# A change to a kernel

A Trainium2 kernel in raw Bass. Each change is traced through the code before it is run; then its result is given, and at the end why.

## The inputs

From the reference program:

~~~python
D_MODEL = 1024
BATCH = 1
SEQ = 512
DEPTH = 1
DEC_BATCH = 1
DEC_SEQ = 64
PAST_LEN = 512
CHUNK = 64
WINDOW = 128
WIN_CHUNKS = WINDOW // CHUNK
ATTN_HEADS = 8
ATTN_KV_HEADS = 2
ATTN_GROUP = ATTN_HEADS // ATTN_KV_HEADS
ATTN_HEAD_DIM = 64
RET_HEADS = 4
RET_KEY_DIM = 128
RET_VALUE_DIM = 256
RET_ROPE_BASE = 10000.0
FFN_HIDDEN = ((8 * D_MODEL + 3 * 256 - 1) // (3 * 256)) * 256
PLE_DIM = 256
NORM_EPS = 1e-6
GN_EPS = 1e-5
IN_SIZES = (ATTN_HEADS * ATTN_HEAD_DIM, ATTN_KV_HEADS * ATTN_HEAD_DIM, ATTN_KV_HEADS * ATTN_HEAD_DIM,
            RET_HEADS * RET_KEY_DIM, RET_HEADS * RET_KEY_DIM, RET_HEADS * RET_VALUE_DIM,
            RET_HEADS * RET_VALUE_DIM, D_MODEL, D_MODEL)
D_IN = sum(IN_SIZES)
kernel_name = 'swa_sink_retention_hybrid_stream_step'
_drawn_inputs = setup_inputs
def setup_inputs(seed: int = 0) -> dict:
    key = jax.random.key(seed)
    ks = jax.random.split(key, 24)
    f32 = jnp.float32
    n_win = min(WINDOW, PAST_LEN)
    def nrm(k, shape, scale):
        return jax.random.normal(k, shape, f32) * scale
    def gain(k):
        return 1.0 + nrm(k, (DEPTH, D_MODEL), 0.01)
    return {
        'x_prompt': nrm(ks[0], (BATCH, SEQ, D_MODEL), 1.0),
        'x_sample': nrm(ks[1], (DEC_BATCH, DEC_SEQ, D_MODEL), 1.0),
        'p_prompt': nrm(ks[2], (DEPTH, BATCH, SEQ, PLE_DIM), 1.0),
        'p_sample': nrm(ks[3], (DEPTH, DEC_BATCH, DEC_SEQ, PLE_DIM), 1.0),
        'cache_attn_k': nrm(ks[4], (DEPTH, DEC_BATCH, n_win, ATTN_KV_HEADS, ATTN_HEAD_DIM), 1.0),
        'cache_attn_v': nrm(ks[5], (DEPTH, DEC_BATCH, n_win, ATTN_KV_HEADS, ATTN_HEAD_DIM), 1.0),
        'state_ret': nrm(ks[6], (DEPTH, DEC_BATCH, RET_HEADS, RET_KEY_DIM, RET_VALUE_DIM), 0.5),
        'g_mix_pre': gain(ks[7]),
        'w_in': nrm(ks[8], (DEPTH, D_MODEL, D_IN), D_MODEL ** -0.5),
        'attn_sinks': nrm(ks[9], (DEPTH, ATTN_HEADS), 1.0),
        'w_branch_attn': nrm(ks[10], (DEPTH, ATTN_HEADS * ATTN_HEAD_DIM, D_MODEL), (ATTN_HEADS * ATTN_HEAD_DIM) ** -0.5),
        'w_branch_ret': nrm(ks[11], (DEPTH, RET_HEADS * RET_VALUE_DIM, D_MODEL), (RET_HEADS * RET_VALUE_DIM) ** -0.5),
        'w_out': nrm(ks[12], (DEPTH, D_MODEL, D_MODEL), D_MODEL ** -0.5),
        'g_mix_post': gain(ks[13]),
        'g_ffn_pre': gain(ks[14]),
        'w_ffn_gate': nrm(ks[15], (DEPTH, D_MODEL, FFN_HIDDEN), D_MODEL ** -0.5),
        'w_ffn_up': nrm(ks[16], (DEPTH, D_MODEL, FFN_HIDDEN), D_MODEL ** -0.5),
        'w_ffn_down': nrm(ks[17], (DEPTH, FFN_HIDDEN, D_MODEL), FFN_HIDDEN ** -0.5),
        'g_ffn_post': gain(ks[18]),
        'w_ple_proj': nrm(ks[19], (DEPTH, PLE_DIM, D_MODEL), PLE_DIM ** -0.5),
        'w_ple_gate': nrm(ks[20], (DEPTH, D_MODEL, D_MODEL), D_MODEL ** -0.5),
    }
def setup_inputs(seed=0):
    import zlib
    import numpy as np
    out = dict(_drawn_inputs(seed))
    spreads = {}
    factors = {'g_mix_pre': 3.462,
     'attn_sinks': 8.0,
     'g_mix_post': 6.909,
     'g_ffn_pre': 7.156,
     'g_ffn_post': 8.0}
    for name, (base, spread) in spreads.items():
        noise = np.random.default_rng([zlib.crc32(name.encode()), seed]).standard_normal(out[name].shape)
        drawn = base * np.exp(spread * noise) if base else spread * noise
        out[name] = __import__('jax').numpy.asarray(drawn.astype(out[name].dtype))
    for name, factor in factors.items():
        out[name] = (out[name] * factor).astype(out[name].dtype)
    return out
~~~

## The kernel

This version passes the check below. Parts that the changes do not touch are left out, as marked.

~~~python
from contextlib import ExitStack
import numpy as np
import concourse.bass as bass
from concourse import mybir
F32 = mybir.dt.float32
F32R = mybir.dt.float32r
ALU = mybir.AluOpType
ACT = mybir.ActivationFunctionType
P = 128
D = 1024
SEQ, DEC = 512, 64
ROWS = SEQ + DEC
# ... lines 13 to 17 left out
GROUP = HEADS // KV
KW = 2 * P
RH, RK, RV = 4, 128, 256
EV = RV // P
FFN = 2816
FT = FFN // P
# ... lines 24 to 87 left out
def wait(eng, sem, value):
    if not (isinstance(value, int) and value <= 0):
        eng.wait_ge(sem, value)
# ... lines 91 to 114 left out
PLAIN = 3
QUART = KD // 2 * P
HT, HP = 3, HALF // 3
PRODUCTS = 7
PLE_FIRST = 6
# ... lines 120 to 125 stand in the diff
    return len(GROUPS[n // KD])
def event_order():
    def both(kind, cs):
        return [(kind, c, h) for c in cs for h in range(2)]
    def split(kind, cs):
        return [(kind, c, h) for h in range(2) for c in cs]
    order = both("out", range(4)) + split("out", range(4, KD)) + both("ple", range(PLE_FIRST))
    order += [("ffn", n, 0) for n in range(4)] + both("ple", range(PLE_FIRST, KD))
    order += [("ffn", n, 1) for n in range(4)] + both("ffn", range(4, 2 * PLAIN))
    for g, tiles in enumerate(GROUPS):
        order += [("prod", i, t) for i in tiles if i >= PLAIN for t in range(PRODUCTS)]
# ... lines 137 to 140 left out
def use_order():
    order = [("out", c) for c in range(KD)] + [("ffn", n) for n in range(2 * PLAIN)]
    for g, tiles in enumerate(GROUPS):
        order += [("prod", i, t) for i in tiles if i >= PLAIN for t in range(PRODUCTS)]
        order += [("down", KD * g + c) for c in range(KD)]
    return order + [("gate", c) for c in range(KD)]
EVENTS = event_order()
EVENT = {e: n + 1 for n, e in enumerate(EVENTS)}
# ... lines 149 to 159 stand in the diff
                quarter[u], freed[u] = quarter[before], last_event(before)
            continue
        size = 1 if u[0] == "prod" else 2
        q += q % size
        quarter[u] = q % 8
        freed[u] = max(reader[(q + i) % 8] for i in range(size))
# ... lines 166 to 176 stand in the diff
        if u[0] == "prod" and u[2] > 1 or u[0] == "gate" and u[1] >= 4:
# ... lines 178 to 188 stand in the diff
    n = 0
    for e in EVENTS:
        if e[0] == "prod":
            b = e[2]
        else:
# ... lines 194 to 199 left out
            elif e[0] == "ple" and e[1] >= PLE_FIRST:
                b = 4 + e[2]
        bank[e], turn[e] = b, used[b]
        used[b] += 1
# ... lines 204 to 206 left out
DOWN_EVENTS = [(c - 2 * KD, h) for kind, c, h in EVENTS if kind == "down" and c >= 2 * KD]
DOWN_SQUARE = {e: n + 1 for n, e in enumerate(DOWN_EVENTS)}
# ... lines 209 to 212 left out
S_STEP = {PS1: 0, PS2: 1, PS4: 2, PS3: 3}
def encoder_layer(nc, x_p, x_s, p_p, p_s, cache_k, cache_v, state_in, g_mix_pre, w_in, sinks_in,
                  w_ba, w_br, w_out, g_mix_post, g_ffn_pre, w_fg, w_fu, w_fd, g_ffn_post, w_pp, w_pg,
                  table_in, scratch, y_p, y_s, k_p, v_p, r_p, k_s, v_s, r_s):
    with ExitStack() as ctx:
        base = (nc.sbuf_base + 63) // 64 * 64
        cursor = [base]
        def place(name, shape, dt=F32, at=None):
            size = int(np.prod(shape[1:])) * 4
# ... lines 222 to 226 left out
        def sem(name):
            return ctx.enter_context(nc.semaphore(name))
# ... lines 229 to 316 left out
        t_low_part = place("t_low_part", [P, 2, KD // 2, HALF], at=fh_at + PLAIN * ROWS * 4)
        t_high_part = place("t_high_part", [P, 2, KD // 2, HALF], at=fl_at + PLAIN * ROWS * 4)
# ... lines 319 to 341 left out
        s_sum = place("s_sum", [P, 4, QUART], at=ph_at)
# ... lines 343 to 358 left out
        gains_in = sem("gains_in")
        ident_in, gain_in = sem("ident_in"), sem("gain_in")
        x_in = [sem(f"x_in{q}") for q in range(QUARTERS)]
        p_in = sem("p_in")
# ... lines 363 to 368 stand in the diff
        ple_in, ple_hi, ple_lo = sem("ple_in"), sem("ple_hi"), sem("ple_lo")
        pe_done = sem("pe_done")
        bank_read = [sem(f"bank_read{b}") for b in range(PRODUCTS)]
        init_done = sem("init_done")
# ... lines 373 to 428 left out
        def raw_of(s):
            return raw[:, s, :] if s < 2 else raw2[:, s - 2, :]
        def hi_of(q):
            return (whi if q < 4 else whi2)[:, q // 2 % 2, q % 2 * QUART:]
        def lo_of(q):
            return (wlo if q < 4 else wlo2)[:, q // 2 % 2, q % 2 * QUART:]
# ... lines 435 to 439 left out
        def gate_high(c):
            return gate_hi[c // 2][:, c % 2, :] if c < 4 else hi_of(QUARTER[("gate", c)])
        def gate_low(c):
            if c < 4:
                s = RAW[("gate", c)]
                return (raw_lo if s < 2 else raw2_lo)[:, s % 2, :]
            return lo_of(QUARTER[("gate", c)])
# ... lines 447 to 452 left out
        def _(sp):
            def load(vs, parts):
                v, s = vs
                wait(sp, lo_ready, 2 * v + s - 1)
                assert len(parts) == 2
                for dst, src in parts:
                    sp.dma_start(dst, src).then_inc(loaded[s], 16)
# ... lines 460 to 472 left out
            def x_quarter(q):
                cols = slice(q * D // QUARTERS, (q + 1) * D // QUARTERS)
                sp.dma_start(x_row[:, 0:RT - 1, cols], x_p[0].rearrange("(r p) n -> p r n", p=P)[:, :, cols]
                             ).then_inc(x_in[q], 16)
                sp.dma_start(x_row[0:DEC, RT - 1, cols], x_s[0][:, cols]).then_inc(x_in[q], 16)
# ... lines 478 to 483 left out
            with sp.Fori(0, GROUP // 2) as i:
                for n in range(2):
                    q_columns(unit(U_Q + n, 2, i), 2 * i + n)
            with sp.Fori(0, RH) as h:
                for n, col in enumerate((C_QR + RK * h, C_GR + RV * h, C_KR + RK * h,
                                         C_VR + RV * h, C_VR + RV * h + P, C_GR + RV * h + P)):
                    columns(unit(U_HEAD + n, 6, h), wi, col)
            with sp.Fori(0, 4) as c:
                columns(unit(U_GATE, 2, c), wi, C_GA + P * c)
                columns(unit(U_GATE + 1, 2, c), wi, C_GB + P * c)
            with sp.Fori(0, 4) as c:
# ... lines 495 to 498 left out
            with sp.Fori(0, 4) as c:
                att_columns(unit(U_MRG2, 2, c), 4 * P + P * c)
                columns(unit(U_MRG2 + 1, 2, c), wbr_v, 4 * P + P * c)
            def load_two(u, view, col, k0=0, ks=KD):
                s = RAW[u]
                if u in (("out", 2), ("out", 3)):
# ... lines 505 to 510 stand in the diff
                sp.dma_start(slot[:, first:ks, :], view[:, k0 + first:k0 + ks, col:col + P]).then_inc(loaded[s], 16)
            for c in range(4):
                load_two(("out", c), wo_v, P * c)
            sp.wait_ge(m_ready, KD)
            for k in range(KP):
                sp.dma_start(raw_p[:, k, :], wpp_v[:, k, :]).then_inc(ple_in, 16)
            for c in range(4, KD):
                load_two(("out", c), wo_v, P * c)
            for n in range(2 * PLAIN):
                load_two(("ffn", n), (wfg_v, wfu_v)[n % 2], P * (n // 2))
            for g, tiles in enumerate(GROUPS):
                for i in tiles:
                    if i >= PLAIN:
                        load_two(("prod", i, 0), wfg_v, P * i)
                        load_two(("prod", i, 1), wfu_v, P * i)
# ... lines 526 to 529 left out
            for c in range(4, KD):
                sp.wait_ge(pe_done, FREED[("gate", c)])
                slot = gate_raw(c).rearrange("p (k n) -> p k n", n=P)
                sp.dma_start(slot, wpg_v[:, :, P * c:P * (c + 1)]).then_inc(gate_in[c - 4], 16)
            for n, (_, c, h) in enumerate(Y_ORDER):
                at, q = slice(c * P, (c + 1) * P), n % 4
                sp.wait_ge(y_rows, n + 1)
                if h == 0:
                    sp.dma_start(y_p[0][0:HALF, at].rearrange("(i p) n -> p i n", p=HP), y_row[0:HP, q, :, :]
                                 ).then_inc(y_out[q], 16)
                else:
                    whole = HALF + 2 * HP
                    sp.dma_start(y_p[0][HALF:whole, at].rearrange("(i p) n -> p i n", p=HP), y_row[0:HP, q, 0:2, :]
                                 ).then_inc(y_out[q], 16)
                    sp.dma_start(y_p[0][whole:SEQ, at], y_row[0:SEQ - whole, q, 2, :]).then_inc(y_out[q], 16)
                    sp.dma_start(y_s[0][:, at], y_row[SEQ - whole:HP, q, 2, :]).then_inc(y_out[q], 16)
            for q in range(4):
                sp.wait_ge(y_out[q], Y_SENT[q])
        @block.tensor
        def _(pe):
            def products(s, a, ks, rhs_h, rhs_l, first, last, tile_at):
                ins = None
                for n, k in enumerate(ks):
                    at = tile_at(k)
                    for m, (w, x) in enumerate(((whi, rhs_h), (whi, rhs_l), (wlo, rhs_h))):
# ... lines 555 to 559 left out
            def run_unit(vs, wa, rhs, ks=KD, k0=0, first=True, last=True, ready=None,
                         between=None):
                (v, s), (w, a) = vs, wa
                if first:
                    wait(pe, acc_free[a], w)
                pe.wait_ge(lo_ready, 2 * v + s + 1)
                rh_, rl_ = rhs
                if between is not None:
                    for part in (range(ks // 2), range(ks // 2, ks)):
                        ins = products(s, a, part, lambda k: rh_[:, k, :], lambda k: rl_[:, k, :],
                                       part[0] == 0, part[-1] == ks - 1, lambda k: k * P)
                        if part[0] == 0:
                            between()
                elif ready is None:
# ... lines 574 to 581 left out
            def run_pair(units, jobs, rhs, ready, lag, before=None, tail=None):
                for step in range(KD + lag):
                    for n, k in ((0, step), (1, step - lag)):
# ... lines 585 to 591 left out
                        if k == 0:
                            wait(pe, acc_free[a], w)
                            pe.wait_ge(lo_ready, 2 * v + s + 1)
# ... lines 595 to 612 left out
            def x_transposes(k):
# ... lines 614 to 617 left out
                wait(pe, xt_copied, k - 1)
                at = 1024 * (k % 2)
                src, col = (x_row, k * P) if k < KD else (p_row, (k - KD) * P)
# ... lines 621 to 654 left out
            def att_piece(piece, p, b):
                n = 2 * b + p
                nq, k0, k1, tiles = block_size(b)
                if piece == "A":
# ... lines 659 to 663 left out
                    wait(pe, att_out, n)
                    wait(pe, v_rows, 2 * b)
# ... lines 666 to 725 left out
            def v_transposes(e, h):
                w, a = unit(J_HEAD + (3, 4)[e], 6, h)
                pe.wait_ge(acc_free[a], w + 1)
                wait(pe, v_rows, 2 * h + e)
# ... lines 730 to 734 left out
            def pieces(place, h, b, r, slot):
                for kind, piece, c in PLACES[place]:
                    if kind == "att":
                        att_piece(piece, c, b)
                    elif kind == "ret" and r is not None:
                        ret_piece(piece, c, r, slot)
                    elif kind == "v" and h is not None:
# ... lines 742 to 773 left out
            def weight(u, k):
                if u[0] == "gate":
                    return gate_high(u[1])[:, k * P:(k + 1) * P], gate_low(u[1])[:, k * P:(k + 1) * P]
                q = QUARTER[u]
                s, at = q // 2, q % 2 * QUART + k * P
                hi, lo = (whi, wlo) if s < 2 else (whi2, wlo2)
                return hi[:, s % 2, at:at + P], lo[:, s % 2, at:at + P]
# ... lines 781 to 785 left out
            def open_bank(e):
# ... lines 787 to 789 left out
                elif b == PB1:
                    pe.wait_ge(yn_ready, 2 * KD)
                elif b < 4:
                    pe.wait_ge(acc_free[b // 2], J_OUT // 2)
                else:
                    pe.wait_ge(att_out, 2 * (RH + 1))
# ... lines 796 to 802 stand in the diff
                        ready(k)
                    ins = triple(e, weight((kind, c), k), x_h[:, k, cols(h)], x_l[:, k, cols(h)], k == 0, k == ks - 1)
                    if k == ks - 1:
                        done(ins, e)
                    if k in hooks:
                        hooks[k]()
            def several(kind, jobs, x_h, x_l, ks=KD, ready=None, hooks={}):
                for k in range(ks):
                    if ready is not None:
                        ready(k)
# ... lines 813 to 819 stand in the diff
                            done(ins, e)
                    if k in hooks:
                        hooks[k]()
            def half_sums_of(h, ready):
# ... lines 824 to 874 left out
            lower, upper = slice(0, KD // 2), slice(KD // 2, KD)
            r0, r1 = cols(0), cols(1)
            factors = {PA0: (yh[:, lower, r0], yl[:, lower, r0]), PA1: (yh[:, upper, r0], yl[:, upper, r0]),
                       PS4: (yh[:, upper, r1], yl[:, upper, r1]), PS1: (th[:, 0], tl[:, 0]),
# ... lines 879 to 885 stand in the diff
                x_h, x_l = factors[t]
                for k in range(KD // 2):
                    ins = triple(e, weight(e, k), x_h[:, k, :], x_l[:, k, :], k == 0, k == KD // 2 - 1)
                done(ins, e)
            def f_wait(i):
                pe.wait_ge(f_lo, (3, 4, 6)[i] if i < PLAIN else PLAIN + i + 1)
            for g, tiles in enumerate(GROUPS):
                for i in tiles:
                    if i >= PLAIN:
                        for t in range(PRODUCTS):
# ... lines 896 to 907 left out
            def y_transposes(n):
                pe.wait_ge(y_ready, n + 1)
                wait(pe, y_rows, n - 1)
# ... lines 911 to 930 left out
        def _(act):
            def split_hi(vs, n=KD * P):
                v, s = vs
                act.wait_ge(loaded[s], 32 * (v + 1))
                wait(act, unit_done, 2 * v + s - 1)
                nc.scalar.activation(whi[:, s, 0:n], raw[:, s, 0:n], ACT.Copy).then_inc(hi_ready, 1)
# ... lines 937 to 942 left out
            def row_squares(r):
# ... lines 944 to 946 left out
                wait(act, squares_ready, r)
# ... lines 948 to 950 left out
            nc.scalar.activation(preload[:, :], zeros[:, 0:1], ACT.Copy)
            act.wait_ge(gain_ready, 1)
            for k in range(KD):
                act.wait_ge(xt_copied, k + 1)
                nc.scalar.activation(xh[:, k, :], x_t[:, k, :], ACT.Copy,
                                     scale=gains[:, k:k + 1]).then_inc(xh_ready, 1)
# ... lines 957 to 961 left out
            def row_factor(n):
                act.wait_ge(bcast_done, n + 1)
                nc.scalar.activation(rb[:, :], small[:, 0:ROWS], ACT.Copy).then_inc(rb_ready, 1)
# ... lines 965 to 967 left out
            for k in range(KP):
                act.wait_ge(xt_copied, KD + k + 1)
                nc.scalar.activation(ph[:, k, :], (ta, tb)[k][:, :], ACT.Copy).then_inc(ph_ready, 1)
# ... lines 971 to 973 left out
            nc.scalar.activation(va[0:DEC, RT, :], att[0:DEC, SEQ:SEQ + P], ACT.Copy).then_inc(va_rows, 1)
            nc.scalar.activation(k_row[:, 0, :], small[:, 1024:1152], ACT.Copy)
            nc.scalar.activation(k_row[0:DEC, 1, :], small[0:DEC, 1152:1280], ACT.Copy).then_inc(kv_rows, 1)
            split_hi(unit(U_HEAD))
            split_hi(unit(U_HEAD + 1))
            def att_piece(piece, p, b):
# ... lines 980 to 987 left out
                elif piece == "B":
                    if 0 in tiles:
                        act.wait_ge(att_t, n + 1)
                        nc.scalar.activation(prob_t[:, 0, 0:GROUP * nq], att[:, 0:GROUP * nq], ACT.Copy).then_inc(att_t0, 1)
                    else:
                        act.sem_inc(att_t0, 1)
                elif piece == "C":
                    act.wait_ge(att_pv, n + 1)
                    src = att[:, 0:2 * nq].rearrange("p (j n) -> p j n", j=2)
                    settled()
                    nc.scalar.activation(o_att[:, 2 * p:2 * p + 2, span(P * b, nq)], src, ACT.Copy).then_inc(att_out, 1)
            def head_job(t, h):
                w, a = unit(J_HEAD + t, 6, h)
                if t in (0, 2):
                    act.wait_ge(acc_free[a], w + 1)
                    m = 2 * h + t // 2
                    wait(act, rotated, m)
                    wait(act, g_ready, m)
                    nc.scalar.activation(tb[0:64, :], zt[64:128, a, :], ACT.Copy)
                    nc.scalar.activation(tb[64:128, :], zt[0:64, a, :], ACT.Copy).then_inc(swap_ready, 1)
                elif t in (1, 5):
                    act.wait_ge(acc_free[a], w + 1)
                    m = 2 * h + t // 5
                    wait(act, g_ready, m)
# ... lines 1012 to 1024 left out
            def pieces(place, b, r):
                for kind, piece, c in PLACES[place]:
                    if kind == "att":
                        att_piece(piece, c, b)
                    elif kind == "ret" and r is not None:
# ... lines 1030 to 1046 left out
            nc.scalar.activation(k_st[:, 0:P], ckt[:, :], ACT.Copy)
            nc.scalar.activation(v_st[:, 0, :], cva[:, :], ACT.Copy).then_inc(cache_staged, 1)
            def branch_parts(tiles):
                for k in tiles:
                    dst, src = (ah[:, k, :], o_att[:, k, :]) if k < GROUP else \
                        (rh[:, k - GROUP, :], o_ret[:, k - GROUP, :])
                    nc.scalar.activation(dst, src, ACT.Copy).then_inc(branch_hi, 1)
# ... lines 1054 to 1075 left out
            def merged(c):
                act.wait_ge(m_ready, c + 1)
                settled()
                nc.scalar.activation(yh[:, span(c, 1), :].rearrange("p a n -> p (a n)"), ta[:, :], ACT.Copy).then_inc(m_hi, 1)
# ... lines 1080 to 1088 left out
                        gate(w, a, sig[:, span(c, 1), n - 2, :].rearrange("p a n -> p (a n)"))
            with act.Fori(0, 3) as c:
                split_hi(unit(U_MRG2 + 2, 2, c), n=GROUP * P)
                split_hi(unit(U_MRG2 + 3, 2, c))
# ... lines 1093 to 1099 stand in the diff
                    act.wait_ge(gate_in[c - 4], 16)
                if c < 4:
                    act.wait_ge(loaded[RAW[("gate", c)]], LOADS[("gate", c)])
                nc.scalar.activation(gate_high(c), gate_raw(c), ACT.Copy).then_inc(hi_ready, 1)
            def hi(u):
                if u in (("out", 0), ("out", 1)):
                    act.wait_ge(unit_done, U_OUT - 1 + u[1])
                elif u in (("out", 2), ("out", 3)):
                    act.wait_ge(unit_done, U_OUT)
                elif FREED[u] > 0:
                    act.wait_ge(pe_done, FREED[u])
                q = QUARTER[u]
                dst = hi_of(q)
                if u[0] != "prod":
                    n = (down_tiles(u[1]) if u[0] == "down" else KD) * P
                    act.wait_ge(loaded[RAW[u]], LOADS[u])
                    nc.scalar.activation(dst[:, 0:n], raw_of(RAW[u])[:, 0:n], ACT.Copy).then_inc(hi_ready, 1)
                elif u[2] in (PA0, PA1, PB1):
# ... lines 1118 to 1123 stand in the diff
                    nc.scalar.activation(dst[:, 0:QUART], s_sum[:, S_STEP[u[2]], :], ACT.Copy).then_inc(hi_ready, 1)
            hi(("out", 0))
            hi(("out", 1))
            merged(7)
            hi(("out", 2))
            hi(("out", 3))
            def out_tile(c, h):
                e = ("out", c, h)
                act.wait_ge(pe_done, EVENT[e])
                nc.scalar.activation(wide[:, c, cols(h)], bank_of(e), ACT.Copy)
                if c == 0:
                    dst = sqacc[:, cols(h)]
                else:
                    n = SQUARES.index((c, h))
                    wait(act, sq_added, n - 1)
                    dst = sq_out[:, n % 2, :]
                nc.scalar.activation(dst, bank_of(e), ACT.Square).then_inc(bank_read[BANK[e]], 1)
            for c in range(4):
# ... lines 1142 to 1144 left out
                if c == 1:
                    act.wait_ge(ple_in, 32)
                    for k in range(KP):
                        nc.scalar.activation(whi_p[:, k, :], raw_p[:, k, :], ACT.Copy).then_inc(ple_hi, 1)
# ... lines 1149 to 1156 left out
            def y_high(k, h, src, n, ready):
                act.wait_ge(ready, n + 1)
                nc.scalar.activation(yh[:, k, cols(h)], src[:, k, cols(h)], ACT.Copy).then_inc(y_hi, 1)
            def ple_tile(c, h):
                e = ("ple", c, h)
                act.wait_ge(pe_done, EVENT[e])
                nc.scalar.activation(proj[:, c, cols(h)], bank_of(e), ACT.Copy).then_inc(bank_read[BANK[e]], 1)
# ... lines 1164 to 1200 left out
            def f_half(i, h):
                e = ("ffn", 2 * i + 1, h)
                act.wait_ge(bank_read[BANK[e]], TURN[e] + 1)
                nc.scalar.activation(fh[:, i, cols(h)], ta[:, cols(h)], ACT.Copy).then_inc(f_hi, 1)
            def t_high(t):
                act.wait_ge(t_ready, 4)
                nc.scalar.activation(th[:, t], t_full(t), ACT.Copy).then_inc(t_hi, 1)
# ... lines 1208 to 1235 left out
            def copy_out(e, dst):
                act.wait_ge(pe_done, EVENT[e])
                nc.scalar.activation(dst, bank_of(e), ACT.Copy).then_inc(bank_read[BANK[e]], 1)
            def f_high(i):
                act.wait_ge(f_ready, i - PLAIN + 1)
                nc.scalar.activation(fh[:, i - GROUPS[group_of(i)][0], :], ta[:, :], ACT.Copy).then_inc(f_hi, 1)
# ... lines 1242 to 1308 left out
            def gate_out(n):
                e = Y_ORDER[n]
                act.wait_ge(pe_done, EVENT[e])
                wait(act, y_ready, n - 1)
# ... lines 1313 to 1315 left out
            def y_rows_out(n):
                act.wait_ge(y_t, n + 1)
                wait(act, y_out[n % 4], Y_BEFORE[n])
                nc.scalar.activation(y_row[0:HP, n % 4, :, :].rearrange("p i n -> p (i n)"), side[n % 2][0:HP, 0:HT * P],
                                     ACT.Copy).then_inc(y_rows, 1)
# ... lines 1321 to 1336 left out
        def _(dve):
            def settled():
                dve.sem_inc(dve_passed, 1)
            def split_lo(vs, n=KD * P):
                v, s = vs
                dve.wait_ge(hi_ready, 2 * v + s + 1)
                nc.vector.tensor_tensor(wlo[:, s, 0:n], raw[:, s, 0:n], whi[:, s, 0:n].bitcast(F32),
                                        ALU.subtract).then_inc(lo_ready, 1)
            def row_factor(n, src, done):
                dve.wait_ge(done[0], done[1])
                nc.vector.tensor_scalar(rowvar[:, 0:RT], src, 1.0 / D, EPS, ALU.mult, ALU.add).then_inc(var_ready, 1)
# ... lines 1348 to 1417 left out
            def att_piece(piece, p, b):
                n = 2 * b + p
                nq, k0, k1, tiles = block_size(b)
                if piece == "A":
# ... lines 1422 to 1434 left out
                    nc.vector.tensor_tensor(top[0:nq, :].rearrange("p (g j) -> p g j", g=KV), pair,
                                            neg_top[0:nq, :].rearrange("p (g j) -> p g j", g=KV), ALU.add).then_inc(att_top, 1)
                elif piece == "N":
                    dve.wait_ge(att_exp, n + 1)
                    nc.vector.tensor_tensor(den[0:nq, :], den[0:nq, :], sink_exp[0:nq, :], ALU.add).then_inc(dve_top, 1)
# ... lines 1440 to 1451 left out
            def ret_piece(piece, c, r, slot):
# ... lines 1453 to 1462 left out
                elif piece == "B":
# ... lines 1464 to 1467 left out
                    else:
                        st, gl = (state_s, T_GLS) if c == RT - 1 else (state_p, T_GL)
                        nc.vector.scalar_tensor_tensor(st[:, :], st[:, :], tab[:, span(gl + r, 1)], ret_dl,
                                                       ALU.mult, ALU.add).then_inc(ret_state, 1)
# ... lines 1472 to 1476 left out
                    nc.vector.tensor_scalar(grstd[:, :], moments[:, 1:2], GN_EPS, None, ALU.add).then_inc(ret_mom, 1)
# ... lines 1478 to 1482 left out
                elif piece == "C":
# ... lines 1484 to 1486 left out
                    src = ret_ot.rearrange("p (e n) -> p e n", e=EV)[:, :, 0:size]
                    gate = gr[:, span(slot, 1), :, at:at + size].rearrange("p a e n -> p (a e) n")
                    nc.vector.tensor_tensor(dst, src, gate, ALU.mult).then_inc(ret_gated, 1)
            def job_out(t, h):
                w, a = unit(J_HEAD + t, 6, h)
                if t in (1, 3):
                    wait(dve, g_ready, 2 * h + t // 3)
                scaled_out(zt[:, a, :], w, a, U_HEAD + t + 6 * h)
            def rotate(t, h, slot):
# ... lines 1496 to 1504 left out
                nc.vector.tensor_tensor(dst, ta[:, :], tb[:, :], ALU.add).then_inc(rotated, 1)
# ... lines 1506 to 1533 left out
            def branch_parts(tiles):
                for k in tiles:
                    dst, hi, src = (al[:, k, :], ah[:, k, :], o_att[:, k, :]) if k < GROUP else \
                        (rl[:, k - GROUP, :], rh[:, k - GROUP, :], o_ret[:, k - GROUP, :])
                    dve.wait_ge(branch_hi, k + 1)
                    nc.vector.tensor_tensor(dst, src, hi.bitcast(F32), ALU.subtract).then_inc(branch_lo, 1)
            for t in range(8):
# ... lines 1541 to 1545 left out
                wait(dve, gate_sig[a], t // 2)
# ... lines 1547 to 1558 left out
            def merge_sum(c, w1, a1):
                dve.wait_ge(acc_free[a1], w1 + 1)
                wait(dve, m_lo, c)
                nc.vector.tensor_tensor(ta[:, :], tb[:, :], mb[:, :], ALU.add).then_inc(m_ready, 1)
# ... lines 1563 to 1596 left out
            def gate_operand(c):
                dve.wait_ge(hi_ready, MADE[("gate", c)])
                nc.vector.tensor_tensor(gate_low(c), gate_raw(c), gate_high(c).bitcast(F32), ALU.subtract).then_inc(lo_ready, 1)
            def lo(u):
                dve.wait_ge(hi_ready, MADE[u])
                q = QUARTER[u]
                dst, high = lo_of(q), hi_of(q).bitcast(F32)
                if u[0] != "prod":
                    n = (down_tiles(u[1]) if u[0] == "down" else KD) * P
# ... lines 1606 to 1617 stand in the diff
            def add_square(c, h):
                e = ("out", c, h)
                n = SQUARES.index((c, h))
                dve.wait_ge(bank_read[BANK[e]], TURN[e] + 1)
                wait(dve, sq_added, n)
                nc.vector.tensor_tensor(sqacc[:, cols(h)], sqacc[:, cols(h)], sq_out[:, n % 2, :], ALU.add).then_inc(sq_added, 1)
            for c in range(4):
# ... lines 1625 to 1632 left out
                lo(("out", c + 4))
            for c in range(4, KD):
                add_square(c, 0)
            def half_var_of(h, n):
                dve.wait_ge(half_sums[h], n + 1)
                nc.vector.tensor_scalar(rowvar[0:HP, HT * h:HT * h + HT], side[h][0:HP, HALF:HALF + HT], 1.0 / D, EPS,
                                        ALU.mult, ALU.add).then_inc(half_var[h], 1)
            def scale(k, h, src, n):
                dve.wait_ge(half_bcast[h], n + 1)
                part = src[:, k, cols(h)]
                nc.vector.tensor_tensor(part, side[h][:, 0:HALF], part, ALU.mult).then_inc(scaled, 1)
            def residual(k, h, src, dst, gain, m, signal):
# ... lines 1645 to 1647 left out
                part = dst[:, k, cols(h)]
                nc.vector.scalar_tensor_tensor(part, src[:, k, cols(h)], gains[:, gain + k:gain + k + 1], part, ALU.mult,
                                               ALU.add).then_inc(signal, 1)
# ... lines 1651 to 1655 left out
            def y_low(k, h, src, m):
                dve.wait_ge(y_hi, 2 * KD * m + KD * h + k + 1)
                nc.vector.tensor_tensor(yl[:, k, cols(h)], src[:, k, cols(h)], yh[:, k, cols(h)].bitcast(F32),
                                        ALU.subtract).then_inc(y_lo, 1)
            def add_res_square(j, h):
# ... lines 1661 to 1667 left out
                nc.vector.tensor_tensor(sqacc[:, cols(h)], first, sq_res[:, n % 3, :], ALU.add).then_inc(sqr_added, 1)
            half_var_of(0, 0)
            add_square(4, 1)
            for k in range(KD):
                scale(k, 0, wide, 0)
# ... lines 1673 to 1706 left out
            def f_half(i, h, n):
# ... lines 1708 to 1710 left out
                wait(dve, f_lo, (0, 1, 0, 3, 2, 4)[n])
# ... lines 1712 to 1742 left out
            lo(("ffn", 4))
            t_sum(2)
            t_sum(3)
            lo(("ffn", 5))
# ... lines 1747 to 1752 left out
            def sum_of(i, t):
                a, b = (("prod", i, n) for n in range(2))
                for part in (a, b):
                    dve.wait_ge(loaded[RAW[part]], LOADS[part])
                a0, a1 = raw_of(RAW[a])[:, 0:QUART], raw_of(RAW[a])[:, QUART:2 * QUART]
                b0, b1 = raw_of(RAW[b])[:, 0:QUART], raw_of(RAW[b])[:, QUART:2 * QUART]
                s1, s2 = s_sum[:, S_STEP[PS1], :], s_sum[:, S_STEP[PS2], :]
                first, second = {PS1: (b0, b1), PS2: (s1, a0), PS4: (s2, a1), PS3: (a0, b0)}[t]
                if t in (PS2, PS4):
                    dve.wait_ge(s_ready, 4 * (i - PLAIN) + S_STEP[t])
                nc.vector.tensor_tensor(s_sum[:, S_STEP[t], :], first, second, ALU.add).then_inc(s_ready, 1)
            def product_operand(i, t):
                if t == PA0:
                    sum_of(i, PS1)
                elif t == PS1:
                    sum_of(i, PS2)
                elif t == PS2:
# ... lines 1770 to 1776 stand in the diff
            first_products(PLAIN, 0)
            first_products(PLAIN, 1)
            f_half(2, 0, 4)
            f_half(2, 1, 5)
            t_low(2)
            first_products(PLAIN, 2)
            t_low(3)
            first_products(PLAIN, 3)
            f_half_low(2, 0, 4)
            f_half_low(2, 1, 5)
            def f_low(i):
                dve.wait_ge(f_hi, PLAIN + i + 1)
                n = i - GROUPS[group_of(i)][0]
                nc.vector.tensor_tensor(fl[:, n, :], ta[:, :], fh[:, n, :].bitcast(F32), ALU.subtract).then_inc(f_lo, 1)
            def u_sums(i):
                p1, p5, p6 = (("prod", i, t) for t in (PA0, PS1, PS2))
                n = i - PLAIN
                dve.wait_ge(bank_read[BANK[p1]], TURN[p1] + 1)
                dve.wait_ge(pe_done, EVENT[p6])
                nc.vector.tensor_tensor(kept[:, 2, :], bank_of(p6), kept[:, 0, :], ALU.add).then_inc(bank_read[BANK[p6]], 1)
                dve.wait_ge(bank_read[BANK[p6]], TURN[p6] + 1)
                nc.vector.tensor_tensor(kept[:, 1, :], bank_of(p5), kept[:, 2, :], ALU.add).then_inc(bank_read[BANK[p5]], 1)
            def gate_sum(i):
                p5, p2, p3 = (("prod", i, t) for t in (PS1, PA1, PS4))
                dve.wait_ge(bank_read[BANK[p5]], TURN[p5] + 1)
                dve.wait_ge(pe_done, EVENT[p3])
                nc.vector.tensor_tensor(zt[:, 1, cols(0)], bank_of(p2), kept[:, 0, :], ALU.add).then_inc(bank_read[BANK[p2]], 1)
                nc.vector.tensor_tensor(zt[:, 1, cols(1)], bank_of(p3), kept[:, 1, :], ALU.add).then_inc(bank_read[BANK[p3]], 1)
            def up_late(i):
                p7 = ("prod", i, PS3)
                dve.wait_ge(pe_done, EVENT[p7])
                nc.vector.tensor_tensor(kept[:, 3, :], bank_of(p7), kept[:, 2, :], ALU.add).then_inc(u3_ready, 1)
                nc.vector.tensor_tensor(up[:, cols(1)], bank_of(p7), kept[:, 1, :], ALU.add).then_inc(bank_read[BANK[p7]], 1)
            def f_out(i):
                n = i - PLAIN
                p4, p7 = ("prod", i, PB1), ("prod", i, PS3)
                dve.wait_ge(pe_done, EVENT[p4])
                dve.wait_ge(u3_ready, n + 1)
                nc.vector.tensor_tensor(up[:, cols(0)], bank_of(p4), kept[:, 3, :], ALU.add).then_inc(bank_read[BANK[p4]], 1)
                dve.wait_ge(bank_read[BANK[p4]], TURN[p4] + 1)
                dve.wait_ge(gate_ready, n + 1)
                dve.wait_ge(f_lo, PLAIN + i)
                nc.vector.scalar_tensor_tensor(ta[:, :], up[:, :], -1.0, tb[:, :], ALU.mult, ALU.mult).then_inc(f_ready, 1)
            def product_out(i, t, first, last):
                if t == PS2:
                    u_sums(i)
                elif t == PS4:
                    gate_sum(i)
                elif t == PS3:
                    up_late(i)
                elif t == PB1:
# ... lines 1828 to 1830 left out
                elif t in (1, 3, 5, 6):
                    lo(("down", KD * group_of(i) + (1, 3, 5, 6).index(t)))
                if t == PA0 and not first:
                    f_low(i - 1)
            for g, tiles in enumerate(GROUPS):
                pairs = [i for i in tiles if i >= PLAIN]
                for i in pairs:
                    for t in range(PRODUCTS):
# ... lines 1839 to 1858 left out
            def add_down_square(c, h):
# ... lines 1860 to 1862 left out
                nc.vector.tensor_tensor(sqacc[:, cols(h)], sqacc[:, cols(h)], sq_out[:, n % 2, :], ALU.add).then_inc(sq_added, 1)
# ... lines 1864 to 1907 left out
            for n, e in enumerate(Y_ORDER):
                _, c, h = e
                dve.wait_ge(bank_read[BANK[e]], TURN[e] + 1)
                wait(dve, y_t, n - 1)
                nc.vector.tensor_tensor(yt[:, n % 2, :], tb[:, cols(n % 2)], proj2[:, c, cols(h)], ALU.mult).then_inc(dve_y, 1)
                dve.wait_ge(dve_y, n + 1)
                nc.vector.tensor_tensor(yt[:, n % 2, :], yt[:, n % 2, :], res2[:, c, cols(h)], ALU.add).then_inc(y_ready, 1)
# ... lines 1915 to 1917 left out
        def _(pool):
# ... lines 1919 to 1971 left out
            def head_job(t, h, slot):
                w, a = unit(J_HEAD + t, 6, h)
                if t in (0, 2):
                    m = 2 * h + t // 2
                    pool.wait_ge(acc_free[a], w + 1)
                    wait(pool, rotated, m)
                    nc.gpsimd.tensor_tensor(ta[:, :], zt[:, a, :], rot[:, 0, :], ALU.mult).then_inc(cos_ready, 1)
                elif t in (1, 5):
# ... lines 1980 to 1986 left out
            def pieces(place, r, rslot):
                for kind, piece, c in PLACES[place]:
                    if kind == "ret" and r is not None:
# ... lines 1990 to 2032 left out
                pool.dma_start(scratch[:, (KD + c) * ROWS:(KD + c + 1) * ROWS], proj[:, c, :]).then_inc(proj_parked, 16)
            pool.wait_ge(sqr_added, 2 * (KD - 1))
            pool.wait_ge(yn_ready, 2 * KD)
            for n in range(2):
# ... lines 2037 to 2042 stand in the diff
            for k in range(KD):
                pool.dma_start(res2[:, k, :], scratch[:, k * ROWS:(k + 1) * ROWS]).then_inc(back_in, 16)
            for k in range(KD):
                pool.dma_start(proj2[:, k, :], scratch[:, (KD + k) * ROWS:(KD + k + 1) * ROWS]).then_inc(back_in, 16)
# ... lines 2047 to 2054 left out
def kernel(**inputs):
# ... lines 2056 to 2059 left out
    for name in INPUTS:
        a = np.ascontiguousarray(inputs[name])
        arrays["in_" + name] = a
        args.append(nc.dram_tensor("in_" + name, a.shape, F32, kind="ExternalInput").ap())
    arrays["in_tables"] = tables()
    args.append(nc.dram_tensor("in_tables", (P, T_ALL), F32, kind="ExternalInput").ap())
    args.append(nc.dram_tensor("x_scratch", (P, 2 * KD * ROWS), F32, kind="Internal").ap())
    for i, shape in enumerate(OUTPUTS):
        args.append(nc.dram_tensor(f"out_{i}", shape, F32, kind="ExternalOutput").ap())
    encoder_layer(nc, *args)
    r = run_bass_kernel_spmd(nc, [arrays], core_ids=[0])
    return tuple(r.results[0][f"out_{i}"] for i in range(len(OUTPUTS)))
~~~

## The check

Each version is built for the chip and then run in the instruction-level simulator with its race detector on. The run must end, and the outputs must be finite and agree with the reference within bounds. A version can fail by a data race, a semaphore race, a deadlock, NaN or inf, wrong values, a read of memory that it has not written, or a refusal by the build. The simulator fills memory that was never written with NaN and refuses most reads of bytes that still belong to an earlier tile. The race detector takes semaphore waits and drains, with what follows from them, as order. Queue order serves between TensorE's matmuls and transposes, except in the row-tile case below; on another engine it does not order a compute instruction's write after an earlier compute instruction's read, whatever the distance. It also counts as data races, when nothing orders them, two engines on one PSUM bank and 32-partition quadrant, reads included; two matmuls from different row tiles of one tiling mode into one bank and quadrant; and two Pool instructions in which different Q7 cores both read or both write the same 16 partitions, the cores being counted from each operand's start partition. A wait on an engine's compute instruction covers its earlier compute instructions. Most reads of SBUF or PSUM bytes last written under another tensor's name are refused, padding included.

## Change 1, to the kernel above

~~~diff
--- before.py
+++ after.py
@@ -120,6 +120,7 @@
 FFN_BANK = {(0, 0): 0, (1, 0): 1, (2, 0): 2, (3, 0): 3, (0, 1): 4, (1, 1): 5, (2, 1): 0, (3, 1): 1,
             (4, 0): 2, (4, 1): 3, (5, 0): 4, (5, 1): 5}
 PA0, PS1, PS2, PA1, PS4, PS3, PB1 = range(PRODUCTS)
+BY_DMA = (PA0, PA1, PB1)
 def group_of(i):
     return next(g for g, tiles in enumerate(GROUPS) if i in tiles)
 def down_tiles(n):
@@ -149,11 +150,14 @@
 def last_event(u):
     return EVENT[u] if u[0] == "prod" else EVENT[u + (1,)]
 def weight_places():
-    quarter, made, freed = {}, {}, {}
+    quarter, made, low, freed = {}, {}, {}, {}
+    halves_by_dma = 0
     reader = [0] * 8
     q = 0
     for n, u in enumerate(use_order()):
         made[u] = U_OUT + n + 1
+        halves_by_dma += u[0] == "prod" and u[2] in BY_DMA
+        low[u] = made[u] - halves_by_dma
         if u[0] == "gate":
             if u[1] >= 4:
                 before = ("down", 2 * KD + u[1])
@@ -166,11 +170,12 @@
         for i in range(size):
             reader[(q + i) % 8] = last_event(u)
         q += size
-    return quarter, made, freed
-QUARTER, MADE, FREED = weight_places()
+    return quarter, made, low, freed
+QUARTER, MADE, LOW, FREED = weight_places()
 def raw_places():
-    place, count, freed = {}, {}, {}
+    place, count, freed, read_by_dma = {}, {}, {}, {}
     used = [U_OUT - 1, U_OUT, 0, 0]
+    readers = [()] * 4
     loads = [U_OUT // 2, U_OUT // 2, 0, 0]
     r = 0
     for u in use_order():
@@ -178,11 +183,14 @@
             continue
         s = r % 4
         loads[s] += 1
-        place[u], count[u], freed[u] = s, 32 * loads[s], used[s]
-        used[s] = MADE[("prod", u[1], PRODUCTS - 1)] if u[0] == "prod" else MADE[u]
+        place[u], count[u], freed[u], read_by_dma[u] = s, 32 * loads[s], used[s], readers[s]
+        used[s] = LOW[("prod", u[1], PS3)] if u[0] == "prod" else LOW[u]
+        readers[s] = ()
+        if u[0] == "prod":
+            readers[s] = tuple((t, u[1]) for t in ((PA0, PA1), (PB1,))[u[2]])
         r += 1
-    return place, count, freed
-RAW, LOADS, RAW_FREED = raw_places()
+    return place, count, freed, read_by_dma
+RAW, LOADS, RAW_FREED, READ_BY_DMA = raw_places()
 def bank_turns():
     bank, turn = {}, {}
     used = [0] * PRODUCTS
@@ -363,6 +371,8 @@
         cache_in = sem("cache_in")
         loaded = [sem(f"loaded{s}") for s in range(4)]
         hi_ready, lo_ready, unit_done = sem("hi_ready"), sem("lo_ready"), sem("unit_done")
+        neg_ready = sem("neg_ready")
+        low_made = {t: sem(f"low_made{t}") for t in BY_DMA}
         acc_free = [sem("acc_free0"), sem("acc_free1")]
         gate_sig = [sem("gate_sig0"), sem("gate_sig1")]
         gate_in = [sem(f"gate_in{c}") for c in range(4)]
@@ -505,6 +515,8 @@
                     sp.wait_ge(unit_done, U_OUT)
                 else:
                     sp.wait_ge(lo_ready, RAW_FREED[u])
+                    for t, i in READ_BY_DMA[u]:
+                        sp.wait_ge(low_made[t], 16 * (i - PLAIN + 1))
                 slot = raw_of(s).rearrange("p (k n) -> p k n", n=P)
                 first = (ks + 1) // 2
                 sp.dma_start(slot[:, 0:first, :], view[:, k0:k0 + first, col:col + P]).then_inc(loaded[s], 16)
@@ -796,7 +808,7 @@
                     pe.wait_ge(att_t1, 2 * (RH + 1))
             def half_unit(kind, c, h, x_h, x_l, ks=KD, ready=None, hooks={}):
                 e = (kind, c, h)
-                pe.wait_ge(lo_ready, MADE[(kind, c)])
+                pe.wait_ge(lo_ready, LOW[(kind, c)])
                 open_bank(e)
                 for k in range(ks):
                     if ready is not None:
@@ -813,7 +825,7 @@
                     for c, h in jobs:
                         e = (kind, c, h)
                         if k == 0:
-                            pe.wait_ge(lo_ready, MADE[(kind, c)])
+                            pe.wait_ge(lo_ready, LOW[(kind, c)])
                             open_bank(e)
                         ins = triple(e, weight((kind, c), k), x_h[:, k, cols(h)], x_l[:, k, cols(h)], k == 0, k == ks - 1)
                         if k == ks - 1:
@@ -879,7 +891,11 @@
                        PS2: (th[:, 1], tl[:, 1]), PS3: (th[:, 2], tl[:, 2]), PB1: (th[:, 3], tl[:, 3])}
             def product(i, t):
                 e = ("prod", i, t)
-                pe.wait_ge(lo_ready, MADE[e])
+                if t in BY_DMA:
+                    pe.wait_ge(hi_ready, MADE[e])
+                    pe.wait_ge(low_made[t], 16 * (i - PLAIN + 1))
+                else:
+                    pe.wait_ge(lo_ready, LOW[e])
                 if i == PLAIN and t in (PS1, PS2, PS3, PB1):
                     pe.wait_ge(t_lo, (PS1, PS2, PS3, PB1).index(t) + 1)
                 open_bank(e)
@@ -1093,7 +1109,7 @@
                 merged(c + 4)
             def gate_operand(c):
                 if c < 2:
-                    act.wait_ge(lo_ready, MADE[("prod", FT - 1, PB1)])
+                    act.wait_ge(lo_ready, LOW[("prod", FT - 1, PS3)])
                 elif c < 4:
                     act.wait_ge(f_lo, PLAIN + FT)
                 else:
@@ -1118,6 +1134,8 @@
                     part = ("prod", u[1], 1 if u[2] == PB1 else 0)
                     act.wait_ge(loaded[RAW[part]], LOADS[part])
                     at = 0 if u[2] == PA0 else QUART
+                    nc.scalar.activation(lo_of(q)[:, 0:QUART], raw_of(RAW[part])[:, at:at + QUART], ACT.Copy,
+                                         scale=-1.0).then_inc(neg_ready, 1)
                     nc.scalar.activation(dst[:, 0:QUART], raw_of(RAW[part])[:, at:at + QUART], ACT.Copy).then_inc(hi_ready, 1)
                 else:
                     act.wait_ge(s_ready, 4 * (u[1] - PLAIN) + S_STEP[u[2]] + 1)
@@ -1606,12 +1624,7 @@
                     src = raw_of(RAW[u])
                 else:
                     n = QUART
-                    if u[2] in (PA0, PA1):
-                        src = raw_of(RAW[("prod", u[1], 0)])[:, (0 if u[2] == PA0 else QUART):]
-                    elif u[2] == PB1:
-                        src = raw_of(RAW[("prod", u[1], 1)])[:, QUART:]
-                    else:
-                        src = s_sum[:, S_STEP[u[2]], :]
+                    src = s_sum[:, S_STEP[u[2]], :]
                 nc.vector.tensor_tensor(dst[:, 0:n], src[:, 0:n], high[:, 0:n], ALU.subtract).then_inc(lo_ready, 1)
             for c in range(2, 4):
                 lo(("out", c))
@@ -1770,7 +1783,8 @@
                     sum_of(i, PS4)
                 elif t == PA1:
                     sum_of(i, PS3)
-                lo(("prod", i, t))
+                if t not in BY_DMA:
+                    lo(("prod", i, t))
             def first_products(i, n):
                 for t in ((PA0, PS1), (PS2, PA1), (PS4, PS3), (PB1,))[n]:
                     product_operand(i, t)
@@ -2037,6 +2051,14 @@
                 half = slice(n * KD // 2, (n + 1) * KD // 2)
                 pool.dma_start(scratch[:, n * KD // 2 * ROWS:(n + 1) * KD // 2 * ROWS].rearrange("p (k n) -> p k n", n=ROWS),
                                res[:, half, :]).then_inc(res_parked, 16)
+            for i in range(PLAIN, FT):
+                for n, t in enumerate(BY_DMA):
+                    pool.wait_ge(neg_ready, len(BY_DMA) * (i - PLAIN) + n + 1)
+                    wait(pool, low_made[t], 16 * (i - PLAIN))
+                    u = ("prod", i, t)
+                    src = raw_of(RAW[("prod", i, t // PB1)])[:, 0 if t == PA0 else QUART:]
+                    pool.dma_start(lo_of(QUARTER[u])[:, 0:QUART], src[:, 0:QUART], accum_op=ALU.add
+                                   ).then_inc(low_made[t], 16)
             pool.wait_ge(res_parked, 32)
             pool.wait_ge(proj_parked, 16 * KD)
             pool.wait_ge(pe_done, EVENT[("prod", FT - 1, PRODUCTS - 1)])
~~~

### Trace

1. The hunks, in order.
   - `BY_DMA = (PA0, PA1, PB1)` is indices 0, 3, 6.
   - `weight_places` returns `LOW`, the `lo_ready` count without the DMA-made halves.
   - `raw_places` releases a raw slot at `LOW[("prod", i, PS3)]` and adds `READ_BY_DMA`.
   - New semaphores are `neg_ready` and three `low_made`.
   - SP's `load_two` waits additionally on `low_made`.
   - PE's `half_unit`, `several` and `product` wait on `LOW`, or on `hi_ready` plus `low_made`.
   - ACT's `gate_operand` wait changes constant.
   - ACT's `hi` writes a negated copy into `lo_of(q)` before its old copy.
   - DVE's `lo` loses three source cases, and `product_operand` skips `lo` for them.
   - Pool gets a loop of accumulating DMAs from `raw` into `lo_of(q)`.

2. Arithmetic. ACT writes `lo_of(q)[:, 0:QUART]` from `raw` with `scale=-1.0`, then Pool adds `raw`. If the low tile is F32R and writes to it round, the result is raw minus the rounded raw, the old value. The tile's placement line is left out. `high` is read through `bitcast(F32)`, which fits an F32R operand tile. On the printed lines the value agrees.

3. Legality of the DMA. It is issued by `pool`, and the Trainium skill's DMA page allows both accumulate and cast only from GpSimd. Source and destination are SBUF, 128 partitions by QUART = 8 // 2 * 128 = 512 elements. The skill does not say whether accumulate and cast combine in one DMA; nothing printed refuses it.

4. Indices. Source for t=0: `t // PB1` = 0, column 0. For t=3: 0, column QUART. For t=6: 1, column QUART. ACT uses `part` 0, 0, 1 and `at` 0, QUART, QUART: identical. `neg_ready` for tile 3 is 1, 2, 3; for tile 4 it is 4, 5, 6; for tile 21 it is 55, 56, 57. ACT makes three per tile in product order. These agree.

5. Counts of `lo_ready`. For tile 3, with base B = `MADE` of the last ffn unit: PA0 has LOW B, PS1 B+1, PS2 B+2, PA1 B+2, PS4 B+3, PS3 B+4, PB1 B+4. DVE emits `lo` for PS1, PS2, PS4 and PS3 only: four increments. Later tiles and `down` units shift by 3 per tile. `half_unit` and `several` use `LOW`, while `hi_ready` still counts every unit, so `MADE` stays right there. The `gate_operand` constant becomes the last tile's PS3, which is the last `lo` of that tile.

6. Does the negated write hit a low quarter still being read? `hi` first does `act.wait_ge(pe_done, FREED[u])`, which covers PE's reads of that quarter, both high and low. The old low writes came before those reads by `lo_ready` or `low_made`. Closed. PE then reads the result after `low_made[t]` reaches 16 * (i - 3 + 1), with `wait(pool, low_made[t], 16 * (i - PLAIN))` keeping one DMA per semaphore in flight. A full count means landed data.

7. Removed waits on DVE: `lo` of PA0, PA1 and PB1 also carried a `hi_ready` wait. Can `sum_of` now overwrite `s_sum` too early? Step 0 is read by ACT, by DVE's `sum_of(i, PS2)` and by `lo(PS1)`, which waits for ACT's `hi_ready`. A self-wait is needed after DVE's own read: `u_sums` waits on `bank_read[BANK[p6]]`, its own increment, and covers earlier DVE work. PS2 and PS4 have `s_ready` self-waits. For step 3, `f_out` has such a self-wait on `p4`. The exact interleave of tiles is in left-out lines, so this closes only as far as the printed order of `product_out` suggests.

8. Raw slot release, the first half of a tile. Readers of `("prod", 3, 0)` are the sums, ACT for PA0 and PA1 (both copies), and two DMAs. SP waits for `lo_ready` at LOW of PS3. That `lo` waits for `hi_ready` ≥ `MADE` of PS3, which comes after ACT's PA0 and PA1 copies, and DVE's last sum (PS3) precedes it in DVE's queue. The DMAs are covered by `low_made[PA0]` and `low_made[PA1]`. Closed.

9. Raw slot release, the second half. The out and ffn units take r = 0 to 13, so `("prod", 3, 0)` is slot 2 and `("prod", 3, 1)` is slot 3. The fourth later load takes slot 3 again, with `RAW_FREED` = LOW of (3, PS3) and `READ_BY_DMA` = ((PB1, 3),). So SP waits for `lo_ready` = B+4 and `low_made[PB1]` ≥ 16. Which reads of slot 3 does that cover?
   - The sums: yes, they precede `lo(PS3)` on DVE.
   - The Pool DMA: yes, by `low_made[PB1]`.
   - ACT's negated copy for PB1: yes, since Pool waited for `neg_ready` ≥ 3 before the DMA.
   - ACT's plain copy for PB1: it stands after the negated copy, reads `raw_of(RAW[part])[:, at:at + QUART]` with `at` = QUART, and raises `hi_ready`.

10. Is that last read covered by anything? Pool's wait is on `neg_ready`, raised by the instruction before it; a wait on a compute instruction covers earlier compute instructions, not later ones. `lo_ready` = B+4 descends from `hi_ready` at `MADE` of PS3, one unit before PB1. The old code waited for `MADE` of PRODUCTS - 1, whose `lo` waited for exactly this copy's `hi_ready`; that edge went with the DVE call.

11. Could another SP wait supply it? `load_two` prints its whole wait list for these loads: `lo_ready` and `low_made`. The three loads between are slots 0, 1 and 2. Slots 0 and 1 were last held by ffn units and slot 2 is released as in step 8, all no later than PS3 of tile 3. SP never waits on `hi_ready` or `pe_done` there. So the second SP DMA, `slot[:, first:ks, :]` with first = 4, writes columns QUART to 2 * QUART of slot 3 with no order against ACT's read of the same bytes. In time the DMA usually takes longer than ACT's copy, but the detector goes by waits, and the pair recurs with every later second-half slot.

12. Deadlock check: Pool enters its loop after `yn_ready`; each DMA needs only ACT's `neg_ready` and its own previous count, and the `res_parked` wait behind it is for Pool's own DMAs. No cycle appears.

13. Weighing: the accumulate with cast (step 3) is a possible refusal without support; the unordered ACT read against SP's reload of the raw slot is present on every schedule, from the first reuse of a second-half slot. The forecast is a data race on `raw` between ACT's high copy of PB1 and the next weight load.

Verdict before the run: it fails with a data race (chance of passing: 6 in 100).

### Result

The version failed with a data race.

~~~text
RaceCondition: Single-core race (core 0)
WRITE(raw2_124) without proper synchronization with prior op READ(raw2_124) which is Activation instruction #346, but this WRITE is only synchronized with Activation instructions through #345. The current op is SDMA packets on HWDGE queue of SP (qSPDynamicHW) engines 0,1,2,3,4,5,6,7,8,9,10,11,12,13,14,15 (#173 on engine 0).
Prior Instruction I-8471 : ACT Activation out=[dt.float32r@whi_55_set+1024:[[2048, 128], [1, 512]]] in=[dt.float32@raw2_124_set+1536:[[2048, 128], [1, 512]], 0, 1, 0] func=ActivationFunctionType.Copy  update:S[hi_ready]++1
Current Instruction I-501 :  SP DMACopy out=[dt.float32@raw2_124_set+1536:[[2048, 128], [128, 4], [1, 128]]] in=[dt.float32@in_w_ffn_up_set+1442432:[[2816, 128], [360448, 4], [1, 128]]] queue=qSPDynamicHW mode=Copy oob_is_err=True cce_op=AluOpType.bypass single_packet=False ant_dge_precooked=True  update:S[loaded3]+=16
~~~

## Trying a fix

Steps 9 and 10 found this fault. Activation #346 (I-8471) is the plain copy of a second half, raising `hi_ready`; SP's wait reaches only #345, the negated copy behind `neg_ready`. Issuing the plain copy first puts both reads behind `neg_ready` and `low_made`, already waited for.

~~~diff
--- before.py
+++ after.py
@@ -1135,7 +1135,7 @@
                     act.wait_ge(loaded[RAW[part]], LOADS[part])
                     at = 0 if u[2] == PA0 else QUART
+                    nc.scalar.activation(dst[:, 0:QUART], raw_of(RAW[part])[:, at:at + QUART], ACT.Copy).then_inc(hi_ready, 1)
                     nc.scalar.activation(lo_of(q)[:, 0:QUART], raw_of(RAW[part])[:, at:at + QUART], ACT.Copy,
                                          scale=-1.0).then_inc(neg_ready, 1)
-                    nc.scalar.activation(dst[:, 0:QUART], raw_of(RAW[part])[:, at:at + QUART], ACT.Copy).then_inc(hi_ready, 1)
                 else:
                     act.wait_ge(s_ready, 4 * (u[1] - PLAIN) + S_STEP[u[2]] + 1)
~~~

SP's `low_made[PB1]` wait follows Pool's `neg_ready` wait, which now covers both ACT reads. PE still waits for `low_made` before using the low tile, so an earlier `hi_ready` exposes nothing, and the `pe_done` wait stands before both writes. No count or space changes. The remaining risk is a fault later in the run, such as a reuse of `s_sum` or of `fl` that leaned on the removed `hi_ready` waits of DVE, or wrong values from the accumulate. A pass is likely. Chance of passing: 82 in 100.

The patched version passed the check.

The run confirms that swapping ACT's two copies suffices in the simulator; the patched version was not run on a chip. The patch cures the fault. It gives up one overlap: Pool's DMA can no longer start beside ACT's plain copy. In `product`, the `hi_ready` wait for the `BY_DMA` cases is now implied by `low_made`. The risks named for `s_sum`, `fl` and the values did not show.

## Why change 1 failed

The deciding rule is from the check: a wait on an engine's compute instruction covers that instruction and its earlier compute instructions, never a later one. Before the change the slot's release waited for `lo_ready` at `MADE` of product 6, and DVE's `lo` for that product waited for the plain copy's `hi_ready`.

On a chip the edge is missing too. The Trainium skill's DMA page gives about 2 µs fixed cost per DMA, so the short ACT copy would likely finish first; harm is not settled and not run.

The trace in hindsight. The forecast was right. Steps 9 to 11 decided it, and they hold: they found the plain copy after the `neg_ready` increment, slot 3, and the second SP DMA from column QUART.

Recounted: LOW runs B, B+1, B+2, B+2, B+3, B+4, B+4; `neg_ready` for tile 21 is 55 to 57; `("prod", 3, 1)` is r = 15 and its reloader r = 19.

Step 3 left accumulate with cast open, and step 2 the value under rounding; the patched version keeps the same DMAs, so the build and simulator accept them. Whether they cast depends on the low tile's placement line, which is left out. Steps 2 and 7 rested partly on left-out lines; the pass also supports their closing in the simulator.

To carry over. When a consumer moves from one semaphore to another raised earlier on the same engine, list that engine's later reads of the buffer and check that the buffer's release still waits for the last of them.
